# A change to a kernel

A Trainium2 kernel in raw Bass. Each change is traced through the code before it is run; then its result is given, and at the end why.

## The inputs

From the reference program:

~~~python
D_MODEL = 1024
BATCH = 1
SEQ = 256
DEPTH = 2
CHUNK = 64
N_MIXERS = 2
N_ATTN_LAYERS = (DEPTH + 1) // 2
N_REC_LAYERS = DEPTH // 2
N_HEADS = 16
HEAD_DIM = D_MODEL // N_HEADS
LEFT_CHUNKS = 8
BAND_CHUNKS = LEFT_CHUNKS + 1
BAND = BAND_CHUNKS * CHUNK
MAX_REL_DIST = 128
N_REL = 2 * MAX_REL_DIST + 1
NEG_INF = -1e30
D_RNN = D_MODEL
N_RG_BLOCKS = 8
RG_BLOCK = D_RNN // N_RG_BLOCKS
CONV_WIDTH = 4
RG_C = 8.0
D_FF = 4 * D_MODEL
RMS_EPS = 1e-6
N_A = DEPTH // 2
N_B = DEPTH - N_A
PLE_DIM = 256
RWKV_HEAD = 64
RWKV_HEADS = D_MODEL // RWKV_HEAD
DECAY_LORA = 64
ICLR_LORA = 64
GN_EPS = 64e-5
DIFF_HEAD = 64
DIFF_HEADS = D_MODEL // (2 * DIFF_HEAD)
ROPE_DIMS = DIFF_HEAD // 4
ROPE_THETA = 500000.0
Q_BLOCK = 128
NORM_EPS = 1e-6
SUBLN_EPS = 1e-5
_drawn_inputs = setup_inputs
def setup_inputs(seed=0):
    out = dict(first_inputs(seed))
    for name, value in second_inputs(seed + 1).items():
        if name != "x":
            out[name + "_2"] = value
    return out
def setup_inputs(seed=0):
    import zlib
    import numpy as np
    out = dict(_drawn_inputs(seed))
    spreads = {}
    factors = {'rec_b_ga': 8.0,
     'rec_b_gx': 8.0,
     'norm_post_2': 3.445,
     'a_lnx_g_2': 4.387,
     'a_lnx_b_2': 3.594,
     'kv_norm_2': 4.99,
     'b_subln_2': 6.981,
     'ple_norm_2': 3.707}
    for name, (base, spread) in spreads.items():
        noise = np.random.default_rng([zlib.crc32(name.encode()), seed]).standard_normal(out[name].shape)
        drawn = base * np.exp(spread * noise) if base else spread * noise
        out[name] = jnp.asarray(drawn.astype(out[name].dtype))
    for name, factor in factors.items():
        out[name] = (out[name] * factor).astype(out[name].dtype)
    return out
~~~

## The kernel

This version passes the check below. Parts that the changes do not touch are left out, as marked.

~~~python
from contextlib import ExitStack
import numpy as np
import concourse.bass as bass
from concourse import mybir
ALU = mybir.AluOpType
ACT = mybir.ActivationFunctionType
F32 = mybir.dt.float32
F32R = mybir.dt.float32r
AX = mybir.AxisListType
P = 128
SEQ, D = 256, 1024
NT, KT = SEQ // P, D // P
HALF = 512
HEADS, HD = 16, 64
EPS = 1e-6
# ... lines 16 to 22 stand in the diff
    SPLITS.append(SPLITS[-1] + (_m // 4 not in PLAIN))
COLS = ["norm_mix0", "norm_mix1", "norm_mlp0", "norm_mlp1", "b_in_x", "b_in_y", "conv_w0", "conv_w1", "conv_w2",
        "conv_w3", "conv_b", "b_ga", "b_gx", "a_param", "norm_pre0", "norm_pre1", "kv_norm",
        "mu0", "mu1", "mu2", "mu3", "mu4", "mu5"]
ROWS = ["b_o", "norm_final", "w0", "a0", "k_k", "k_a", "r_k", "lnx_g", "lnx_b", "norm_post0", "ple_norm0",
        "subln", "norm_post1", "ple_norm1"]
CONSTS = {}
_at = 0
# ... lines 31 to 35 left out
def shape_constants():
# ... lines 37 to 49 left out
    k = np.arange(SEQ)[None, :]
    put("causal", np.concatenate([np.where(k <= P + r, 0, -1e30), np.where(s <= r, 0, -1e30)], 1))
    inv = np.float32(500000.0) ** (-np.arange(0, 16, 2, dtype=np.float32) / np.float32(16))
    ang = (np.arange(SEQ, dtype=np.float32)[:, None] * inv.astype(np.float32)[None, :]).astype(np.float32)
# ... lines 54 to 58 left out
    return c
def build(nc, x, w, cols, rows, consts, relt, lora1, lora2, pT, lam, out):
    with ExitStack() as ctx:
        def sb(name, shape):
            return ctx.enter_context(nc.sbuf_tensor(name, shape, F32))
        def sem(name):
            return ctx.enter_context(nc.semaphore(name))
        ring = sb("ring", [P, RING, PIECE])
# ... lines 67 to 73 stand in the diff
        row = sb("row", [P, 5, D])
        con = sb("con", [P, N_CONSTS])
        small = sb("small", [P, 1024])
        psum = ctx.enter_context(nc.psum_tensor("psum", [P, 8, HALF], F32))
        def C(name):
            a, n = CONSTS[name]
            return con[:, a:a + n]
        ident = C("ident")
# ... lines 82 to 89 left out
        def view(off, *dims):
            n = int(np.prod(dims))
            assert off + n <= ARENA, (off, dims)
            return shaped(arena[:, off:off + n], dims)
        def place_r(name, off, n):
            assert off + n <= ARENA
# ... lines 96 to 109 left out
        S = 2048
# ... lines 111 to 125 left out
        (T_H0, T_Q, T_K, T_O, T_H1, T_N2, T_H3, T_N5, T_BET, T_KAP, T_RH, T_KH, T_YA, T_H6, T_H7, T_KB, T_QB, T_OB,
         T_H8) = range(19)
        SPLIT_T = {T_H0, T_O, T_H1, T_N2, T_H3, T_YA, T_H6, T_H7, T_OB, T_H8}
        BANK_OF, ACT_BANKS, DVE_BANKS, PREVIOUS, _last = [], [0], [0], [], {}
        for _i in range(T_H8 + 1):
# ... lines 131 to 156 left out
        def evacuate(eng, inst, b, dst, gain=None):
# ... lines 158 to 161 left out
            if gain is None:
                dd = dst[:, 2 * b:2 * b + 2, :]
                ins = nc.scalar.copy(dd, filling(g)) if on_act else nc.vector.tensor_copy(dd, filling(g))
# ... lines 165 to 172 left out
        def evacuate_high(act, inst, *pairs, between=None):
            for b in range(4):
                g = 4 * inst + b
                act.wait_ge(tp_filled, g + 1)
                for dst, gain in pairs:
                    if gain is None:
                        ins = nc.scalar.copy(dst[:, 2 * b:2 * b + 2, :], filling(g))
# ... lines 180 to 205 left out
        engines = {}
# ... lines 207 to 216 left out
        lor_landed, lam_landed = sem("lor_landed"), sem("lam_landed")
# ... lines 218 to 220 left out
        proj_act, proj_dve, kk_raw, kk_sq, kk_var, kk_root, kk_unit, k_ready, beta_kap, khat, bonus = (
            sem(n) for n in ("proj_act", "proj_dve", "kk_raw", "kk_sq", "kk_var", "kk_root", "kk_unit", "k_ready",
                             "beta_kap", "khat", "bonus"))
        xg_high, xg_low, hg_ready, h_tile0 = sem("xg_high"), sem("xg_low"), sem("hg_ready"), sem("h_tile0")
        part_sq, part_gain, h_half, gate_gain = sem("part_sq"), sem("part_gain"), sem("h_half"), sem("gate_gain")
        core_filled, core_dve, core_act, core_pool = ([sem(f"{n}{b}") for b in range(2)] for n in
                                                      ("core_filled", "core_dve", "core_act", "core_pool"))
        state_filled, state_ready, ys_filled, y_sq, y_var, y_root, y_ready, bv_ready, y_cent = (
            sem(n) for n in ("state_filled", "state_ready", "ys_filled", "y_sq", "y_var", "y_root", "y_ready",
                             "bv_ready", "y_cent"))
        e_act, gate_act, ge_ready = sem("e_act"), sem("gate_act"), sem("ge_ready")
        kv_act, kv_dve, roped, lam_sum, lam_exp, comb_ready, o_act, o_sq, o_var, o_root, od_ready = (
            sem(n) for n in ("kv_act", "kv_dve", "roped", "lam_sum", "lam_exp", "comb_ready", "o_act", "o_sq", "o_var",
                             "o_root", "od_ready"))
        qn, kn, vn = (view(i * S, NT, D) for i in (0, 1, 2))
        qT, kT = view(3 * S, KT, SEQ), view(4 * S, KT, SEQ)
        on = view(5 * S, NT, D)
# ... lines 238 to 241 left out
        XH, XL, XBH, XBL = (shaped(place_r(name, at * S, S), (KT, SEQ)) for name, at in
                            (("x_high", 10), ("x_low", 11), ("xb_high", 6), ("xb_low", 7)))
        xT2, xTb2 = (XH, XL), (XBH, XBL)
        def junk_at(i):
            return view((5 if i < 6 else 8) * S, NT, D)
# ... lines 247 to 250 left out
        zr, zz = view(0, 4, SEQ), view(1024, 4, SEQ)
        zh, zl = (shaped(place_r(name, at * S, S), (2, 4, SEQ)) for name, at in (("zz_high", 1), ("zz_low", 2)))
        def used_piece(eng, m):
            eng.wait_ge(piece_used, m + 1)
        def used(eng, n):
            used_piece(eng, 4 * n + 3)
# ... lines 257 to 263 left out
        def transposed(pe, inst):
            return lambda i: bank_out(pe, 4 * inst + i)
        def pe_chunk(pe, n, c, lhs, banks_free, ready=None):
            for i in range(4):
# ... lines 268 to 271 left out
                if i == 0 and banks_free is not None:
                    banks_free(pe, c)
                for t in range(NT):
                    tt = slice(t * P, (t + 1) * P)
                    for j in range(2):
                        k = 2 * i + j
                        if n in PLAIN:
                            pairs = ((lhs[:, k, tt], raw(m, 2, HALF)[:, j, :]),)
                        else:
                            pairs = parts([x_[:, k, tt] for x_ in lhs], (high(m, 2, HALF)[:, j, :], low(m, 2, HALF)[:, j, :]))
# ... lines 282 to 285 left out
        def pe_linear(pe, first, chunks, lhs, banks_free=None, ready=None):
            for c in range(chunks):
                pe_chunk(pe, first + c, c, lhs, banks_free, ready if c == 0 else None)
        def pe_feature_tile(pe, m, out, ready=None):
            piece_ready(pe, m)
            for k in range(KT):
                if ready is not None and k % 2 == 0:
                    ready(k // 2)
                for q, (a, b) in enumerate(parts((high(m, KT, P)[:, k, :], low(m, KT, P)[:, k, :]), [x_[:, k, :] for x_ in xT2])):
                    ins = nc.tensor.matmul(out, a, b, start=(k == 0 and q == 0), stop=(k == KT - 1 and q == 2))
            ins.then_inc(piece_used, 1)
        xn = view(0, NT, D)
        xb = view(2 * S, KT, SEQ + 3)
        yg, xc, rg, ig, aa, th, bb_, hs = (view(i * S, KT, SEQ) for i in (4, 5, 6, 7, 8, 9, 0, 1))
# ... lines 300 to 302 left out
        vN, kap, bet, kN = (view(i * S, NT, D) for i in (0, 1, 2, 3))
        Pd, Pi, Pp, aN, rN = (view(i * S, NT, D) for i in (4, 5, 6, 7, 8))
        gN, tmp1, tmp2, sg = view(9 * S, NT, D), view(9 * S, NT, D), view(10 * S, NT, D), view(11 * S, NT, D)
        yN = rN
        KR = view(4 * S, KT, 2, SEQ)
        bT, khT = view(6 * S, KT, SEQ), view(7 * S, KT, SEQ)
        xTs = view(XT, KT, SEQ + 1)
        dT = view(14 * S, KT, SEQ)
        xm = [view(13 * S, KT, SEQ), view(12 * S, KT, SEQ)]
        xn5 = view(4 * S, NT, D)
        lora2_sb = view(8 * S, 2, D)
        lora1_sb = view(9 * S, 2, KT, 64)
        lt = view(10 * S, 2, SEQ)
# ... lines 316 to 320 left out
        XX = [view(WORK + 4864 * b + 3584, 4, P) for b in range(2)]
        BV = [view(WORK + 4864 * b + 4096, 4, 64) for b in range(2)]
        WU = [view(WORK + 4864 * b + 4352, 4, P) for b in range(2)]
        Sg = [None] + [view(WORK + 512 * g, KT, 64) for g in range(3)]
        stmp = view(2 * S, KT, 64)
        xg = view(9 * S, KT, SEQ)
        bonus_v = row[:, 0:2, :]
        bon = little(32).rearrange("p (t h) -> p t h", t=NT)
# ... lines 329 to 338 stand in the diff
        hg = view(2 * S, NT, D)
        DVE_AT = {s_: i for i, s_ in enumerate(["x0", "x1", "x2", "x3", 1, 2, 3, 4, 5, 6, 7, 8, 9, 11])}
        ACT_AT = {s_: i for i, s_ in enumerate([2, 3, 4, 6, 8, 10, 11])}
        PE_AT = {s_: i for i, s_ in enumerate(["x0", "x1", "x2", "x3"] + list(range(1, 12)))}
        def core_wait(eng, sems, table, pp, b, step):
            eng.wait_ge(sems[b], pp * len(table) + table[step] + 1)
        kD, vD, qD, gD = (view(i * S, NT, D) for i in (0, 1, 2, 3))
        kDT, qDT, oD, oD2 = view(4 * S, KT, SEQ), view(5 * S, KT, SEQ), view(6 * S, NT, D), view(7 * S, NT, D)
# ... lines 347 to 364 left out
        def attention_act(act, split_until):
            for hh in range(HEADS + 1):
# ... lines 367 to 374 left out
                if hh >= 1:
# ... lines 376 to 379 left out
                    nc.scalar.copy(sbuf_pt[:, g % 2, :], psum[:, 6 + g % 2, 0:384]).then_inc(pt_copied, 1)
        def mlp_act(act, m, split_until):
# ... lines 382 to 393 left out
            split_until(min(w2_piece(m, 7, 3) + 1 + AHEAD, 4 * W_RKVG))
# ... lines 395 to 402 left out
        def mlp_dve(dve, settle, m, i):
# ... lines 404 to 418 left out
            for t in range(NT):
                for c in range(2):
                    part = h[:, t, c * HALF:(c + 1) * HALF]
# ... lines 422 to 425 left out
        def mlp_pe(pe, m, inst):
            for kind, c in mlp_order():
                for f in range(4):
                    if kind == 1:
                        if c >= 2 and f % 2 == 0:
                            pe.wait_ge(z_relu, 16 * m + 2 * (c - 2) + f // 2 + 1)
                        pe_feature_tile(pe, w1_piece(m, c, f), psum[:, 4 + 2 * (c % 2) + f // 2, (f % 2) * SEQ:(f % 2 + 1) * SEQ],
                                        transposed(pe, inst) if c == 0 and f == 0 else None)
                    else:
# ... lines 435 to 437 left out
                        for t in range(NT):
                            for half in range(2):
                                hf = slice(half * HALF, (half + 1) * HALF)
# ... lines 441 to 451 left out
        def _(sp):
# ... lines 453 to 455 left out
            for m in range(4 * W_TILES):
# ... lines 457 to 471 left out
        def _(pool):
            made = [0]
            def low_until(until):
                for m in range(made[0], until):
                    if m // 4 not in PLAIN:
                        pool.wait_ge(high_made, SPLITS[m] + 1)
                        nc.gpsimd.tensor_tensor(low(m), raw(m), read(high(m)), ALU.subtract).then_inc(low_made, 1)
                made[0] = until
            def load_row(r):
                pool.dma_start(row[:, r % 5, :], bass.AP(rows.tensor, r * D, [[0, P], [1, D]])).then_inc(row_landed[r % 5], 16)
            for r in range(5):
                load_row(r)
            low_until(20)
# ... lines 485 to 489 left out
            low_until(4 * W_RKVG)
            pool.wait_ge(h_ready, 3)
            pool.dma_start(lora1_sb, lora1).then_inc(lor_landed, 16)
            pool.dma_start(lora2_sb[0:64], lora2).then_inc(lor_landed, 16)
# ... lines 494 to 500 left out
            for j in range(2):
                hl = slice(j * HALF, (j + 1) * HALF)
                pool.wait_ge(kk_unit, j + 1)
                nc.gpsimd.tensor_tensor(bet[:, :, hl], kap[:, :, hl], aN[:, :, hl], ALU.mult).then_inc(pool_step, 1)
                pool.wait_ge(pool_step, 2 + 2 * j)
                nc.gpsimd.tensor_tensor(bet[:, :, hl], bet[:, :, hl], Pi[:, :, hl], ALU.mult).then_inc(pool_step, 1)
                pool.wait_ge(pool_step, 3 + 2 * j)
                nc.gpsimd.tensor_tensor(kap[:, :, hl], kap[:, :, hl], Pp[:, :, hl], ALU.mult).then_inc(beta_kap, 1)
                pool.wait_ge(proj_dve, j + 1)
                nc.gpsimd.tensor_tensor(kN[:, :, hl], kN[:, :, hl], Pi[:, :, hl], ALU.mult).then_inc(khat, 1)
            pool.wait_ge(kk_unit, 2)
            load_row(9)
            pool.wait_ge(proj_act, 4)
            pool.wait_ge(bonus, 2)
            nc.gpsimd.tensor_tensor(bonus_v.rearrange("p t (h d) -> p t h d", d=HD), vN.rearrange("p t (h d) -> p t h d", d=HD),
                                    bon.unsqueeze(3).broadcast_to([P, NT, HEADS, HD]), ALU.mult).then_inc(bv_ready, 1)
            for pp in range(4):
                for b in range(2):
                    core_wait(pool, core_dve, DVE_AT, pp, b, "x3")
                    nc.gpsimd.tensor_tensor(U[b][:, :, 0, :], U[b][:, :, 1, :], ident.unsqueeze(1).broadcast_to([P, 4, P]),
# ... lines 521 to 532 stand in the diff
            pool.dma_start(lamb, bass.AP(lam.tensor, 0, [[0, P], [64, 4], [1, 64]])).then_inc(lam_landed, 16)
            pool.wait_ge(con_landed, 16)
            cosb = C("cos").rearrange("p (t f) -> p t f", t=NT).unsqueeze(2).broadcast_to([P, NT, 16, 8])
# ... lines 536 to 544 stand in the diff
                    ins = nc.gpsimd.tensor_tensor(rt[d], s0, s1, ALU.mult)
                ins.then_inc(pool_step, 1)
                n += 1
                pool.wait_ge(pool_step, n)
# ... lines 549 to 561 stand in the diff
            engines["act"] = act
            steps = [0]
            def settle(ins):
                steps[0] += 1
                ins.then_inc(act_step, 1)
                act.wait_ge(act_step, steps[0])
            def moments(i, src=h, tiles_ready=None):
                for t in range(NT):
# ... lines 570 to 576 left out
            LAST = 4 * W_TILES
            def split_until(until):
                for m in range(made[0], min(until, LAST)):
                    if m // 4 not in PLAIN:
# ... lines 581 to 583 left out
                        nc.scalar.copy(high(m), raw(m)).then_inc(high_made, 1)
                made[0] = max(made[0], until)
            def split_for(n):
                split_until(4 * n + 4 + AHEAD)
# ... lines 588 to 591 left out
            for c, (dst, half) in enumerate(QKV):
                split_for(W_QKV + c)
                used(act, W_QKV + c)
                act.wait_ge(rstd_ready, 1)
                nc.scalar.activation(dst[:, 0, half * HALF:(half + 1) * HALF], psum[:, 2 * (c % 2), :], ACT.Copy,
# ... lines 597 to 602 left out
            split_for(W_O + 1)
# ... lines 604 to 614 left out
            for i in range(4):
                used_piece(act, 4 * W_GATES + i)
                for j in range(2):
                    f = 2 * i + j
                    nc.scalar.activation(rg[:, f, :], psum[:, 4 + i % 2, j * SEQ:(j + 1) * SEQ], ACT.Sigmoid,
                                         bias=c8("b_ga")[:, f:f + 1])
                    ins = nc.scalar.activation(ig[:, f, :], psum[:, 6 + i % 2, j * SEQ:(j + 1) * SEQ], ACT.Sigmoid,
# ... lines 622 to 637 left out
            for i in range(4):
                split_until(4 * W_RO + 2 * i)
                used_piece(act, 4 * W_INY + 2 * i + 1)
                for j in range(2):
                    f = 2 * i + j
                    ins = nc.scalar.activation(yg[:, f, :], psum[:, i, j * SEQ:(j + 1) * SEQ], ACT.Gelu_apprx_tanh,
                                               bias=c8("b_in_y")[:, f:f + 1])
                ins.then_inc(y_read, 1)
                if i >= 2:
# ... lines 647 to 649 left out
                    nc.scalar.copy(XBH[:, u, :], og[:, u, :]).then_inc(og_high, 1)
            split_until(4 * W_RO + 8)
            split_for(W_RO + 1)
# ... lines 653 to 656 left out
            for i, src in ((4, h), (5, hg)):
                for t in range(NT):
# ... lines 659 to 662 left out
                    ins = nc.scalar.activation(view((i + 1) * S, NT, D)[:, t, :], src[:, t, :], ACT.Square,
# ... lines 664 to 668 left out
            for b in ODD_EVEN(T_N5)[0]:
                evacuate(act, T_N5, b, xTs[:, :, 1:SEQ + 1], c8("norm_pre0"))
            def pair_out(c):
                return psum[:, 2 * (c % 2):2 * (c % 2) + 2, :]
            def projected(c, dst):
                used(act, W_RKVG + c)
                nc.scalar.copy(dst[:, :, (c % 2) * HALF:(c % 2 + 1) * HALF], pair_out(c)).then_inc(proj_act, 1)
            def key_norm(j):
                hl = slice(j * HALF, (j + 1) * HALF)
                act.wait_ge(kk_raw, j + 1)
                nc.scalar.activation(tmp1[:, :, hl], kap[:, :, hl], ACT.Square).then_inc(kk_sq, 1)
# ... lines 680 to 683 left out
            nc.scalar.activation(lt[0:64, 0, :], psum[0:64, 4, 0:SEQ], ACT.Tanh).then_inc(lora_out, 1)
            act.wait_ge(lora_filled, 2)
            nc.scalar.copy(lt[0:64, 1, :], psum[0:64, 5, 0:SEQ]).then_inc(lora_out, 1)
# ... lines 687 to 701 left out
            nc.scalar.copy(pc.rearrange("p f g -> p (f g)"), psum[:, 4, 0:32]).then_inc(last_read, 1)
# ... lines 703 to 706 left out
            for pp in range(4):
                for s_ in (2, 3, 4, 6, 8, 10, 11):
                    for b in range(2):
# ... lines 710 to 712 left out
                        if s_ == 2:
                            act.wait_ge(core_pool[b], pp + 1)
                            nc.scalar.copy(U[b][:, :, 1, :], four(1))
                            ins = nc.scalar.copy(BV[b], psum[:, B + 3, 0:256].rearrange("p (q n) -> p q n", q=4))
                        elif s_ == 3:
                            nc.scalar.copy(U[b][:, :, 1, :], four(1))
                            ins = nc.scalar.copy(XX[b], four(2))
                        elif s_ == 4:
                            ins = nc.scalar.copy(XX[b], four(2))
                        elif s_ in (6, 8):
                            ins = nc.scalar.copy(XX[b], four(1))
                        elif s_ == 10:
                            ins = nc.scalar.activation(WU[b], four(1), ACT.Copy, scale=-1.0)
                        else:
                            nc.scalar.copy(MN[:, f, 0:3, :].rearrange("p g i -> p (g i)"), psum[:, B + 2, 0:192])
                            nc.scalar.copy(MN[:, f, 3:5, :].rearrange("p g i -> p (g i)"), psum[:, B + 3, 0:128])
                            dst = yN[:, :, 2 * f * HD:(2 * f + 2) * HD].rearrange("p t (h d) -> p h t d", d=HD)
                            ins = nc.scalar.copy(dst, psum[:, B, 0:256].rearrange("p (h t d) -> p h t d", h=2, t=NT))
# ... lines 731 to 733 left out
            for q in range(2):
                u = slice(4 * q, 4 * q + 4)
                nc.scalar.copy(XBH[:, u, :], xg[:, u, :]).then_inc(xg_high, 1)
                split_until(4 * W_RKVG + 26 + 6 * q)
# ... lines 738 to 741 left out
            for j in range(2):
                split_for(W_RKVG + 6 + j)
                used(act, W_RKVG + 6 + j)
                nc.scalar.activation(gN[:, :, j * HALF:(j + 1) * HALF], pair_out(j), ACT.Silu).then_inc(proj_act, 1)
# ... lines 746 to 748 left out
            def square_half(src, c, t, e):
                nc.scalar.activation(view(8 * S, NT, D)[:, t, c * HALF:(c + 1) * HALF], src, ACT.Square,
                                     accum_out=pss[e][:, c, t:t + 1]).then_inc(part_sq, 1)
            def out_norm(i, first, e_n):
                for c in range(2):
                    split_for(first + c)
                    used(act, first + c)
                    square_half(pair_out(c)[:, 0], c, 0, 2 * e_n)
# ... lines 757 to 781 stand in the diff
            act.wait_ge(lam_sum, 1)
            nc.scalar.activation(lame, lams, ACT.Exp).then_inc(lam_exp, 1)
            act.wait_ge(rstd_ready, 9)
            for c, dst in enumerate((kD, vD, qD, gD)):
                for j in range(2):
                    split_for(W_KV + 2 * c + j)
                    used(act, W_KV + 2 * c + j)
                    hl = slice(j * HALF, (j + 1) * HALF)
                    if c < 3:
                        ins = nc.scalar.activation(dst[:, 0, hl], pair_out(j)[:, 0], ACT.Copy, scale=rstd[:, 16:17])
                    else:
                        for t in range(NT):
                            ins = nc.scalar.activation(dst[:, t, hl], pair_out(j)[:, t], ACT.Silu,
                                                       scale=rstd[:, 16 + t:17 + t])
                    ins.then_inc(kv_act, 1)
# ... lines 797 to 802 stand in the diff
                src = psum[:, 2 * g:2 * g + 2, :].rearrange("p b (h t d) -> p (b h) t d", h=2, t=NT)
                nc.scalar.activation(dst, src, ACT.Square).then_inc(o_sq, 1)
            def heads_root(g):
                act.wait_ge(o_var, g + 1)
                u = slice(4 * g, 4 * g + 4)
                nc.scalar.activation(rt_y[:, :, u], vr_y[:, :, u], ACT.Sqrt).then_inc(o_root, 1)
            for hh in range(HEADS + 2):
                split_until(min(4 * W_OUT_B + 6 + hh, 4 * W_OUT_B + 8))
# ... lines 811 to 819 left out
                if hh >= 3 and hh % 2 == 1:
                    g = (hh - 3) // 2
                    act.wait_ge(pt_filled, HEADS + g + 1)
                    if g >= 2:
                        act.wait_ge(pv_done, HEADS + g - 1)
                    nc.scalar.copy(pt2[:, g % 2, :], psum[:, 6 + g % 2, 0:384]).then_inc(pt_copied, 1)
            heads_root(0)
            heads_square(1)
# ... lines 828 to 834 stand in the diff
            steps = [0]
            def settle(ins):
                steps[0] += 1
                ins.then_inc(dve_step, 1)
                dve.wait_ge(dve_step, steps[0])
            def rms(i, n=D, eps=EPS):
                dve.wait_ge(stat_sum, i + 1 if i < 6 else i - 1)
                nc.vector.tensor_scalar(var[:, 2 * i:2 * i + 2], ss[:, 2 * i:2 * i + 2], 1.0 / n, eps, ALU.mult,
# ... lines 843 to 846 left out
            def residual(first, chunks=2):
                for c in range(chunks):
                    used(dve, first + c)
                    for t in range(NT):
                        part = h[:, t, c * HALF:(c + 1) * HALF]
# ... lines 852 to 856 left out
            for c, (dst, half) in enumerate(QKV):
                used(dve, W_QKV + c)
                nc.vector.tensor_scalar(dst[:, 1, half * HALF:(half + 1) * HALF], psum[:, 2 * (c % 2) + 1, :],
# ... lines 860 to 917 left out
            for i in range(4):
                used_piece(dve, 4 * W_INX + 2 * i + 1)
                for j in range(2):
                    f = 2 * i + j
                    ins = nc.vector.tensor_scalar(xb[:, f, 3:], psum[:, i, j * SEQ:(j + 1) * SEQ],
# ... lines 923 to 925 left out
                for tap in range(4):
                    wc = c8(f"conv_w{tap}")
                    for j in range(2):
                        f = 2 * i + j
                        src, o = xb[:, f, tap:tap + SEQ], xc[:, f, :]
# ... lines 931 to 975 left out
            nc.vector.tensor_scalar(var[:, 10:12], r45, 1.0 / D, EPS, ALU.mult, ALU.add).then_inc(stat_var, 1)
# ... lines 977 to 984 left out
            def mix(i):
                name = MIXES[i]
                if name == "r":
                    used(dve, W_RKVG + 1)
                if name == "g":
                    dve.wait_ge(bonus, 2)
                for k in range(KT):
                    if i == 0 and k % 2 == 0:
                        b = k // 2
                        if b in ODD_EVEN(T_N5)[1]:
                            evacuate(dve, T_N5, b, xTs[:, :, 1:SEQ + 1], c8("norm_pre0"))
                        bank_out(dve, 4 * T_N5 + b)
                        settle(nc.vector.tensor_tensor(dT[:, k:k + 2, :], xTs[:, k:k + 2, 0:SEQ], xTs[:, k:k + 2, 1:SEQ + 1],
                                                       ALU.subtract))
                    ins = nc.vector.scalar_tensor_tensor(out=mixture[name][:, k, :], in0=dT[:, k, :],
                                                         scalar=c8(f"mu{MU[name]}")[:, k:k + 1],
                                                         in1=xTs[:, k, 1:SEQ + 1], op0=ALU.mult, op1=ALU.add)
# ... lines 1002 to 1011 left out
            for i, (dst, name) in enumerate(((sg, "w0"), (aN, "a0"))):
                r_ = row_of(name)
                dve.wait_ge(lora2_filled, i + 1)
                nc.vector.tensor_tensor(dst, four_banks, r_.unsqueeze(1).broadcast_to([P, NT, D]), ALU.add).then_inc(lora2_read, 1)
# ... lines 1016 to 1020 left out
            for j in range(2):
                hl = slice(j * HALF, (j + 1) * HALF)
                over = lambda r_: r_[:, hl].unsqueeze(1).broadcast_to([P, NT, HALF])
                heads = lambda a: a[:, :, hl].rearrange("p t (h d) -> p t h d", d=HD)
                per_head = lambda a: a.unsqueeze(3).broadcast_to([P, NT, 8, HD])
                dve.wait_ge(proj_act, j + 1)
                nc.vector.tensor_tensor(kap[:, :, hl], kN[:, :, hl], over(row_of("k_k")), ALU.mult).then_inc(kk_raw, 1)
                dve.wait_ge(sig_ready, 2)
                for t in range(NT):
                    ins = nc.vector.scalar_tensor_tensor(out=tmp2[:, t, hl], in0=aN[:, t, hl], scalar=1.0,
                                                         in1=row_of("k_a")[:, hl], op0=ALU.subtract, op1=ALU.mult)
                settle(ins)
                nc.vector.scalar_tensor_tensor(out=kN[:, :, hl], in0=tmp2[:, :, hl], scalar=1.0, in1=kN[:, :, hl],
# ... lines 1034 to 1043 left out
            for j in range(2):
                hl = slice(j * HALF, (j + 1) * HALF)
                heads = lambda a: a[:, :, hl].rearrange("p t (h d) -> p t h d", d=HD)
                used(dve, W_RKVG + 4 + j)
# ... lines 1048 to 1050 left out
                nc.vector.tensor_tensor(rN[:, :, hl], pr, Pd[:, :, hl], ALU.mult)
                nc.vector.tensor_tensor(tmp1[:, :, hl], pr, kN[:, :, hl], ALU.mult).then_inc(proj_dve, 1)
                dve.wait_ge(proj_dve, j + 1)
                settle(nc.vector.tensor_tensor(tmp1[:, :, hl], tmp1[:, :, hl],
                                               row_of("r_k")[:, hl].unsqueeze(1).broadcast_to([P, NT, HALF]), ALU.mult))
# ... lines 1056 to 1123 left out
            both = lambda r_: r_.unsqueeze(1).broadcast_to([P, NT, D])
# ... lines 1125 to 1128 left out
            dve.wait_ge(proj_act, 6)
            nc.vector.tensor_tensor(yN, yN, gN, ALU.mult).then_inc(y_ready, 1)
            def add_normed(i, e):
                dve.wait_ge(part_sq, 4 * e + 4)
                rows2 = slice(2 * i, 2 * i + 2)
                settle(nc.vector.tensor_tensor(ss[:, rows2], pss[e][:, 0, :], pss[e][:, 1, :], ALU.add))
                nc.vector.tensor_scalar(var[:, rows2], ss[:, rows2], 1.0 / D, EPS, ALU.mult, ALU.add).then_inc(stat_var, 1)
# ... lines 1136 to 1138 left out
                for c in range(2):
                    hl = slice(c * HALF, (c + 1) * HALF)
                    for t in range(NT):
                        ins = nc.vector.scalar_tensor_tensor(out=h[:, t, hl], in0=posted[:, t, hl],
                                                             scalar=rstd[:, 2 * i + t:2 * i + t + 1], in1=h[:, t, hl],
                                                             op0=ALU.mult, op1=ALU.add)
                    ins.then_inc(h_half if c == 0 else h_ready, 1)
            def out_gain(i, first, e_n, name):
                g_ = row_of(name)
                for c in range(2):
                    hl = slice(c * HALF, (c + 1) * HALF)
                    used(dve, first + c)
                    for t in (1, 0):
                        if t == 0:
                            dve.wait_ge(part_sq, 8 * e_n + 2 * c + 1)
                        nc.vector.tensor_tensor(posted[:, t, hl], psum[:, 2 * c + t, :], g_[:, hl], ALU.mult).then_inc(part_gain, 1)
                dve.wait_ge(part_gain, 4 * e_n + 4)
                add_normed(i, 2 * e_n)
            def embed_dve(i, e_n, T, name):
                evacuate_low(dve, T, (XH, XL, None))
                dve.wait_ge(e_act, e_n + 1)
                g_ = row_of(name)
# ... lines 1161 to 1167 stand in the diff
                add_normed(i, 2 * e_n + 1)
            evacuate_low(dve, T_YA, (XH, XL, None))
            out_gain(6, W_OUT_A, 0, "norm_post0")
            dve.wait_ge(h_ready, 6)
            embed_dve(7, 0, T_H6, "ple_norm0")
            dve.wait_ge(h_ready, 7)
            evacuate_low(dve, T_H7, (XBH, XBL, c8("kv_norm")), (XH, XL, c8("norm_pre1")))
            dve.wait_ge(lam_landed, 16)
# ... lines 1176 to 1182 left out
            for c, dst in enumerate((kD, vD, qD)):
                for j in range(2):
                    used(dve, W_KV + 2 * c + j)
                    nc.vector.tensor_scalar(dst[:, 1, j * HALF:(j + 1) * HALF], psum[:, 2 * j + 1, :], rstd[:, 17:18], None,
# ... lines 1187 to 1190 left out
            def heads_var(g):
                dve.wait_ge(o_sq, g + 1)
                u = slice(4 * g, 4 * g + 4)
                settle(nc.vector.tensor_reduce(vr_y[:, :, u], oD2[:, :, g * HALF:(g + 1) * HALF].rearrange(
                    "p t (h d) -> p t h d", d=P), AX.X, ALU.add))
                nc.vector.tensor_scalar(vr_y[:, :, u], vr_y[:, :, u], 1.0 / P, 1e-5, ALU.mult, ALU.add).then_inc(o_var, 1)
            def heads_norm(g):
                dve.wait_ge(o_root, g + 1)
                u, hl = slice(4 * g, 4 * g + 4), slice(g * HALF, (g + 1) * HALF)
                settle(nc.vector.reciprocal(rs_y[:, :, u], rt_y[:, :, u]))
                dst = oD[:, :, hl].rearrange("p t (h d) -> p h t d", d=P)
# ... lines 1202 to 1205 left out
                nc.vector.scalar_tensor_tensor(out=oD[:, :, hl], in0=oD[:, :, hl], scalar=1.0 - LAM0, in1=gD[:, :, hl],
                                               op0=ALU.mult, op1=ALU.mult).then_inc(od_ready, 1)
# ... lines 1208 to 1237 left out
            out_gain(9, W_OUT_B, 1, "norm_post1")
            dve.wait_ge(h_ready, 8)
            embed_dve(10, 1, T_H8, "ple_norm1")
        @block.tensor
        def _(pe):
# ... lines 1243 to 1249 left out
            pe_linear(pe, W_QKV, 6, xT2, qkv_free, transposed(pe, T_H0))
# ... lines 1251 to 1283 left out
            pe_linear(pe, W_O, 2, xT2, None, transposed(pe, T_O))
# ... lines 1285 to 1289 left out
            for i in range(4):
                for j in range(2):
                    pe_feature_tile(pe, 4 * W_INX + 2 * i + j, psum[:, i, j * SEQ:(j + 1) * SEQ],
                                    transposed(pe, T_N2) if i == 0 and j == 0 else None)
            for i in range(4):
# ... lines 1295 to 1299 left out
                for j in range(2):
                    f = 2 * i + j
                    nc.tensor.matmul(psum[:, 4 + i % 2, j * SEQ:(j + 1) * SEQ], gw[:, 0, j, :], xc[:, f, :], start=True, stop=True)
                    ins = nc.tensor.matmul(psum[:, 6 + i % 2, j * SEQ:(j + 1) * SEQ], gw[:, 0, 2 + j, :], xc[:, f, :], start=True, stop=True)
                ins.then_inc(piece_used, 1)
            for i in range(4):
                pe.wait_ge(x_read, i + 1)
                for j in range(2):
                    pe_feature_tile(pe, 4 * W_INY + 2 * i + j, psum[:, i, j * SEQ:(j + 1) * SEQ])
            pe_linear(pe, W_RO, 2, xTb2, lambda pe, c: pe.wait_ge(y_read, 2 * c + 2), lambda i: pe.wait_ge(og_low, i // 2 + 1))
# ... lines 1310 to 1315 left out
            def rkv_free(pe, c):
                if c >= 2:
                    pe.wait_ge(proj_act, c - 1)
            def project(name, c):
                pe_chunk(pe, W_RKVG + c, c, mixture[name], rkv_free, mixed(name) if c % 2 == 0 else None)
            def decay_banks(i):
                for t in range(NT):
                    for half in range(2):
                        ins = nc.tensor.matmul(psum[:, 4 + 2 * t + half, :], lt[0:64, i, t * P:(t + 1) * P],
                                               lora2_sb[0:64, i, half * HALF:(half + 1) * HALF], start=True, stop=True)
                ins.then_inc(lora2_filled, 1)
            project("k", 0)
            pe.wait_ge(lor_landed, 32)
            evacuated(pe, T_N5)
            for i, name in enumerate(("w", "a")):
                mixed(name)(3)
                for k in range(KT):
                    ins = nc.tensor.matmul(psum[0:64, 4 + i, 0:SEQ], lora1_sb[:, i, k, :], mixture[name][:, k, :],
# ... lines 1334 to 1344 left out
            for t in range(NT):
                for half in range(2):
                    ins = nc.tensor.matmul(psum[:, 4 + 2 * t + half, :], C("tri_incl"), sg[:, t, half * HALF:(half + 1) * HALF],
# ... lines 1348 to 1365 left out
            pe.wait_ge(proj_act, 4)
# ... lines 1367 to 1466 left out
            pe.wait_ge(state_ready, 3)
            for g in (1, 2, 3):
                t, c = g // 2, g % 2
                for hh in range(HEADS):
                    f, p0 = hh // 2, HD * (hh % 2)
                    ins = nc.tensor.matmul(psum[64 * c:64 * c + 64, 4 + 2 * t + hh % 2, f * 64:(f + 1) * 64],
                                           KR[p0:p0 + HD, f, 1, t * P + 64 * c:t * P + 64 * c + 64], Sg[g][p0:p0 + HD, f, :],
                                           start=True, stop=True)
# ... lines 1475 to 1499 stand in the diff
                    pe.wait_ge(kv_act, c - 1)
# ... lines 1501 to 1506 stand in the diff
            pe_transposes(pe, T_QB, qD)
            evacuated(pe, T_QB)
            pe.wait_ge(kv_act, 8)
            for hh in range(HEADS + 4):
                if hh < HEADS:
                    if hh >= 2:
                        pe.wait_ge(sc_read, HEADS + hh - 1)
                    p0, f = HD * (hh % 2), hh // 2
                    q, k = qDT[p0:p0 + HD, f, :], kDT[p0:p0 + HD, f, :]
                    nc.tensor.matmul(psum[:, 4 + hh % 2, 0:256], q[:, P:2 * P], k, start=True, stop=True)
# ... lines 1517 to 1522 stand in the diff
                    v = vD[:, :, g * P:(g + 1) * P]
                    nc.tensor.matmul(o[:, 0], pt[:, 256:384], v[:, 0], start=True, stop=True)
                    nc.tensor.matmul(o[:, 1], pt[:, 0:128], v[:, 0], start=True, stop=False)
                    nc.tensor.matmul(o[:, 1], pt[:, 128:256], v[:, 1], start=False, stop=True).then_inc(pv_done, 1)
                if 3 <= hh < HEADS + 3 and hh % 2 == 1:
                    g = (hh - 3) // 2
                    pe.wait_ge(comb_ready, g + 1)
                    if g >= 2:
                        pe.wait_ge(pt_copied, HEADS + g - 1)
                    for j in range(3):
                        ins = nc.tensor.transpose(psum[:, 6 + g % 2, j * P:(j + 1) * P], sd[:, (2 * g) % 4, j * P:(j + 1) * P], ident)
# ... lines 1534 to 1540 stand in the diff
    def cols_tile(wm, c):
        tiles.append(wm[:, c * HALF:(c + 1) * HALF].reshape(KT, P, HALF).transpose(1, 0, 2).reshape(P, 4096))
    def rows_tile(wm, c):
        tiles.append(wm[c * HALF:(c + 1) * HALF].reshape(4, P, D).transpose(1, 0, 2).reshape(P, 4096))
    def feature_tiles(wm, c):
        tiles.append(wm[:, c * HALF:(c + 1) * HALF].reshape(KT, P, 4, P).transpose(1, 2, 0, 3).reshape(P, 4096))
    def mlp(m):
        w1, w2 = f("mlp_w1")[m], f("mlp_w2")[m]
        feature_tiles(w1, 0)
        for c in range(1, 8):
# ... lines 1551 to 1559 stand in the diff
    for c in (0, 2, 4, 1, 3, 5):
        cols_tile(qkv, c)
    for c in range(2):
        cols_tile(f("attn_w_o")[0], c)
    mlp(0)
    for c in range(2):
        feature_tiles(f("rec_w_in")[0], c)
    gates = np.stack([f(n)[0].reshape(4, 2, P, P) for n in ("rec_w_ga", "rec_w_gx")], 1)
    tiles.append(np.stack([gates, gates], 1).transpose(4, 0, 1, 2, 3, 5).reshape(P, 4096))
    for c in (2, 3):
        feature_tiles(f("rec_w_in")[0], c)
    for c in range(2):
        cols_tile(f("rec_w_o")[0], c)
    mlp(1)
# ... lines 1574 to 1589 stand in the diff
    b_in, cw, mu = f("rec_b_in")[0], f("rec_conv_w")[0], f("a_mu_2")[0]
    vals = {"norm_mix0": f("norm_mix")[0], "norm_mix1": f("norm_mix")[1], "norm_mlp0": f("norm_mlp")[0],
            "norm_mlp1": f("norm_mlp")[1], "b_in_x": b_in[:D], "b_in_y": b_in[D:], "conv_b": f("rec_conv_b")[0],
            "b_ga": f("rec_b_ga")[0].reshape(-1), "b_gx": f("rec_b_gx")[0].reshape(-1), "a_param": f("rec_a_param")[0],
            "norm_pre0": f("norm_pre_2")[0], "norm_pre1": f("norm_pre_2")[1], "kv_norm": f("kv_norm_2")}
    vals |= {f"conv_w{i}": cw[i] for i in range(4)} | {f"mu{i}": mu[i] for i in range(6)}
    cols = np.stack([col(vals[n]) for n in COLS], 1)
    rv = {"b_o": f("rec_b_o")[0], "norm_final": f("norm_final"), "w0": f("a_w0_2")[0], "a0": f("a_a0_2")[0],
# ... lines 1598 to 1606 left out
    pT = f("p_2")[:, 0].transpose(0, 2, 1).reshape(2, 2, P, SEQ).transpose(2, 0, 1, 3)
    lam = f("b_lambda_2")[0].reshape(1, 256)
    x = f("x")[0]
    return {"x": x, "w": w, "cols": cols, "rows": rows, "consts": shape_constants(), "relt": relt, "lora1": lora1,
            "lora2": lora2, "pT": pT, "lam": lam}
def kernel(**inputs):
# ... lines 1613 to 1617 left out
    out = nc.dram_tensor("out", (SEQ, D), F32, kind="ExternalOutput").ap()
    build(nc, **aps, out=out)
    r = run_bass_kernel_spmd(nc, [arrays], core_ids=[0])
    return r.results[0]["out"].reshape(1, SEQ, D)
~~~

## The check

Each version is built for the chip and then run in the instruction-level simulator with its race detector on. The run must end, and the outputs must be finite and agree with the reference within bounds. A version can fail by a data race, a semaphore race, a deadlock, NaN or inf, wrong values, a read of memory that it has not written, or a refusal by the build. The simulator fills memory that was never written with NaN and refuses most reads of bytes that still belong to an earlier tile.

## Change 1, to the kernel above

~~~diff
--- before.py
+++ after.py
@@ -16,7 +16,7 @@
 PIECE = 1024
 RING = 8
 W_QKV, W_O, W_MLP0, W_INX, W_GATES, W_INY, W_RO, W_MLP1 = 0, 6, 8, 24, 26, 27, 29, 31
-W_RKVG, W_OUT_A, W_PLE0, W_KV, W_QG, W_OUT_B, W_PLE1, W_TILES = 47, 55, 57, 60, 64, 68, 70, 73
+W_RKVG, W_PLE0, W_OUT_A, W_GATE0, W_KV, W_QG, W_PLE1, W_OUT_B, W_GATE1, W_TILES = 47, 55, 56, 58, 60, 64, 68, 69, 71, 73
 PLAIN = {W_GATES, W_PLE0, W_PLE1} | set(range(W_RKVG, W_RKVG + 6))
 SPLITS = [0]
 for _m in range(4 * W_TILES):
@@ -67,7 +67,7 @@
         ring_r = nc.alloc_sbuf_tensor_at("ring_r", [P, RING, PIECE], F32R, offset=nc.sbuf_base - 4 * RING * PIECE,
                                          align_bytes=32)
         h = sb("h", [P, NT, D])
-        ARENA = 32800
+        ARENA = 34816
         arena = sb("arena", [P, ARENA])
         arena_base = nc.sbuf_base - 4 * ARENA
         col = sb("col", [P, len(COLS), KT])
@@ -329,10 +329,10 @@
         pc = little(32).rearrange("p (f g) -> p f g", f=KT)
         nrm = [[little(16).rearrange("p (t h) -> p t h", t=NT) for _ in range(2)] for _ in range(2)]
         mu_y, vr_y, rt_y, rs_y = (little(32).rearrange("p (t h) -> p t h", t=NT) for _ in range(4))
-        eN, ge = view(4 * S, NT, D), view(5 * S, NT, D)
+        eN, ge = [view(4 * S, NT, D), view(32768, NT, D)], view(5 * S, NT, D)
         pss = [little(4).rearrange("p (c t) -> p c t", c=2) for _ in range(4)]
         posted = view(6 * S, NT, D)
-        pT_sb = view(7 * S, 2, SEQ)
+        pT_sb = [view(7 * S, 2, SEQ), view(8 * S + 1024, 2, SEQ)]
         MIXES = ["k", "w", "a", "v", "r", "g"]
         MU = {"r": 0, "k": 1, "v": 2, "g": 3, "w": 4, "a": 5}
         mixture = {"k": xm[0], "w": view(4 * S, KT, SEQ), "a": view(5 * S, KT, SEQ), "v": xm[1], "r": xm[0], "g": xg}
@@ -521,12 +521,12 @@
                                             ALU.add).then_inc(core_pool[b], 1)
             for q in range(2):
                 pool.wait_ge(xg_high, q + 1)
+                if q == 0:
+                    pool.dma_start(pT_sb[0], pT[:, 0]).then_inc(lor_landed, 16)
                 u = slice(4 * q, 4 * q + 4)
                 nc.gpsimd.tensor_tensor(XBL[:, u, :], xg[:, u, :], read(XBH[:, u, :]), ALU.subtract).then_inc(xg_low, 1)
                 low_until(4 * W_RKVG + 26 + 6 * q)
             low_until(4 * W_PLE0)
-            used(pool, W_RKVG + 7)
-            pool.dma_start(pT_sb, pT[:, 0]).then_inc(lor_landed, 16)
             pool.wait_ge(y_ready, 1)
             for r in range(10, 14):
                 load_row(r)
@@ -536,9 +536,11 @@
             sinb = C("sin").rearrange("p (t f) -> p t f", t=NT).unsqueeze(2).broadcast_to([P, NT, 16, 8])
             n = 5
             for i, (a, count) in enumerate(((kD, 2), (qD, 6))):
-                low_until(4 * (W_QG if i == 0 else W_OUT_B))
+                low_until(4 * (W_QG if i == 0 else W_PLE1))
                 pool.wait_ge(kv_act, count)
                 pool.wait_ge(kv_dve, count)
+                if i == 0:
+                    pool.dma_start(pT_sb[1], pT[:, 1]).then_inc(lor_landed, 16)
                 v = a.rearrange("p t (s d) -> p t s d", d=64)
                 x1, x2 = v[:, :, :, 0:8], v[:, :, :, 8:16]
                 for d, s0, s1 in ((0, x1, cosb), (1, x2, sinb), (2, x2, cosb), (3, x1, sinb)):
@@ -549,13 +551,11 @@
                 nc.gpsimd.tensor_tensor(x1, rt[0], rt[1], ALU.subtract)
                 nc.gpsimd.tensor_tensor(x2, rt[2], rt[3], ALU.add).then_inc(roped, 1)
                 pool.wait_ge(roped, i + 1)
-            low_until(4 * W_PLE1)
+            low_until(4 * W_GATE1)
             pool.wait_ge(kv_act, 8)
             sl = ROWS.index("subln")
             pool.wait_ge(row_landed[sl % 5], 16 * (sl // 5 + 1))
             nc.gpsimd.tensor_tensor(gD, gD, row[:, sl % 5, :].unsqueeze(1).broadcast_to([P, NT, D]), ALU.mult).then_inc(gate_gain, 1)
-            pool.wait_ge(od_ready, 2)
-            pool.dma_start(pT_sb, pT[:, 1]).then_inc(lor_landed, 16)
             low_until(4 * W_TILES)
         @block.scalar
         def _(act):
@@ -757,25 +757,27 @@
                     act.wait_ge(part_gain, 4 * e_n + 2 * c + 1)
                     square_half(pair_out(c)[:, 1], c, 1, 2 * e_n)
                 post_root(i)
-            def embed(i, tile, e_n, T):
+            def embedding(tile, e_n):
                 split_for(tile)
                 used(act, tile)
                 for c in range(2):
-                    ins = nc.scalar.copy(eN[:, :, c * HALF:(c + 1) * HALF], pair_out(c))
+                    ins = nc.scalar.copy(eN[e_n][:, :, c * HALF:(c + 1) * HALF], pair_out(c))
                 ins.then_inc(e_act, 1)
+            def embed(i, tile, e_n, T):
                 evacuate_high(act, T, (XH, None))
                 for c in range(2):
-                    split_for(tile + 1 + c)
-                    used(act, tile + 1 + c)
+                    split_for(tile + c)
+                    used(act, tile + c)
                     hl = slice(c * HALF, (c + 1) * HALF)
                     nc.scalar.activation(ge[:, :, hl], pair_out(c), ACT.Sigmoid).then_inc(gate_act, 1)
                     act.wait_ge(ge_ready, 2 * e_n + c + 1)
                     for t in range(NT):
                         square_half(ge[:, t, hl], c, t, 2 * e_n + 1)
                 post_root(i)
+            embedding(W_PLE0, 0)
             evacuate_high(act, T_YA, (XH, None))
             out_norm(6, W_OUT_A, 0)
-            embed(7, W_PLE0, 0, T_H6)
+            embed(7, W_GATE0, 0, T_H6)
             act.wait_ge(h_ready, 7)
             evacuate_high(act, T_H7, (XBH, c8("kv_norm")), (XH, c8("norm_pre1")))
             moments(8)
@@ -797,6 +799,7 @@
             for inst, dst in ((T_KB, kDT), (T_QB, qDT)):
                 for b in ODD_EVEN(inst)[0]:
                     evacuate(act, inst, b, dst)
+            embedding(W_PLE1, 1)
             def heads_square(g):
                 act.wait_ge(pv_done, HEADS + 4 * g + 4)
                 dst = oD2[:, :, g * HALF:(g + 1) * HALF].rearrange("p t (h d) -> p h t d", d=P)
@@ -828,7 +831,7 @@
             heads_root(1)
             evacuate_high(act, T_OB, (XH, None))
             out_norm(9, W_OUT_B, 1)
-            embed(10, W_PLE1, 1, T_H8)
+            embed(10, W_GATE1, 1, T_H8)
         @block.vector
         def _(dve):
             engines["dve"] = dve
@@ -1161,7 +1164,7 @@
                 for c in range(2):
                     dve.wait_ge(gate_act, 2 * e_n + c + 1)
                     hl = slice(c * HALF, (c + 1) * HALF)
-                    nc.vector.tensor_tensor(ge[:, :, hl], ge[:, :, hl], eN[:, :, hl], ALU.mult).then_inc(ge_ready, 1)
+                    nc.vector.tensor_tensor(ge[:, :, hl], ge[:, :, hl], eN[e_n][:, :, hl], ALU.mult).then_inc(ge_ready, 1)
                     dve.wait_ge(ge_ready, 2 * e_n + c + 1)
                     settle(nc.vector.tensor_tensor(posted[:, :, hl], ge[:, :, hl],
                                                    g_[:, hl].unsqueeze(1).broadcast_to([P, NT, HALF]), ALU.mult))
@@ -1475,25 +1478,28 @@
             ins.then_inc(ys_filled, 1)
             for j in range(2):
                 pe_chunk(pe, W_RKVG + 6 + j, j, xTb2, None, (lambda i: pe.wait_ge(xg_low, i // 2 + 1)) if j == 0 else None)
-            pe.wait_ge(y_ready, 1)
-            def embed_pe(tile, e_n, T):
+            def embedding_pe(tile, e_n, banks_free):
                 pe.wait_ge(lor_landed, 48 + 16 * e_n)
-                pe.wait_ge(part_sq, 8 * e_n + 4)
-                pe.wait_ge(part_gain, 4 * e_n + 4)
                 for c in range(2):
+                    banks_free(c)
                     for k in range(2):
                         m = 4 * tile + 2 * c + k
                         piece_ready(pe, m)
                         for t in range(NT):
-                            ins = nc.tensor.matmul(psum[:, 2 * c + t, :], pT_sb[:, k, t * P:(t + 1) * P],
+                            ins = nc.tensor.matmul(psum[:, 2 * c + t, :], pT_sb[e_n][:, k, t * P:(t + 1) * P],
                                                    raw(m)[:, c * HALF:(c + 1) * HALF], start=(k == 0), stop=(k == 1))
                         ins.then_inc(piece_used, 1)
+            def gate_pe(tile, e_n, T):
                 pe_transposes(pe, T, h, h_halves(pe, 6 + 2 * e_n))
-                pe.wait_ge(e_act, e_n + 1)
-                pe_linear(pe, tile + 1, 2, xT2, None, transposed(pe, T))
+                pe.wait_ge(part_sq, 8 * e_n + 4)
+                pe.wait_ge(part_gain, 4 * e_n + 4)
+                pe_linear(pe, tile, 2, xT2, None, transposed(pe, T))
+            embedding_pe(W_PLE0, 0, lambda c: pe.wait_ge(proj_act, 5 + c))
+            pe.wait_ge(y_ready, 1)
             pe_transposes(pe, T_YA, yN)
+            pe.wait_ge(e_act, 1)
             pe_linear(pe, W_OUT_A, 2, xT2, None, transposed(pe, T_YA))
-            embed_pe(W_PLE0, 0, T_H6)
+            gate_pe(W_GATE0, 0, T_H6)
             pe_transposes(pe, T_H7, h, h_halves(pe, 7))
             def kvqg_free(pe, c):
                 if c >= 2:
@@ -1501,6 +1507,9 @@
                     pe.wait_ge(kv_dve, min(c - 1, 6))
             for c in range(8):
                 pe_chunk(pe, W_KV + c, c, xTb2 if c < 4 else xT2, kvqg_free, transposed(pe, T_H7) if c == 0 else None)
+            def gate_free(c):
+                pe.wait_ge(kv_act, 7 + c)
+            embedding_pe(W_PLE1, 1, gate_free)
             pe.wait_ge(roped, 1)
             pe_transposes(pe, T_KB, kD)
             pe.wait_ge(roped, 2)
@@ -1517,6 +1526,8 @@
                     nc.tensor.matmul(psum[:, 4 + hh % 2, 256:384], q[:, 0:P], k[:, 0:P], start=True, stop=True).then_inc(sc_done, 1)
                 if hh >= 5 and hh % 2 == 1:
                     g = (hh - 5) // 2
+                    if g == 0:
+                        pe.wait_ge(e_act, 2)
                     pe.wait_ge(pt_copied, HEADS + g + 1)
                     pt = pt2[:, g % 2, :]
                     o = psum[:, g // 2, :].rearrange("p (h t d) -> p h t d", t=NT, d=P)[:, g % 2]
@@ -1534,7 +1545,7 @@
                     ins.then_inc(pt_filled, 1)
             pe_transposes(pe, T_OB, oD, lambda b: pe.wait_ge(od_ready, b // 2 + 1))
             pe_linear(pe, W_OUT_B, 2, xT2, None, transposed(pe, T_OB))
-            embed_pe(W_PLE1, 1, T_H8)
+            gate_pe(W_GATE1, 1, T_H8)
 def layout(inp):
     f = lambda n: np.ascontiguousarray(np.asarray(inp[n]))
     tiles = []
@@ -1551,9 +1562,10 @@
             feature_tiles(w1, c)
             rows_tile(w2, c - 1)
         rows_tile(w2, 7)
-    def ple(i):
+    def ple_embed(i):
         half = f("ple_w_2")[i].reshape(2, P, D).transpose(1, 0, 2).reshape(P, 2048)
         tiles.append(np.concatenate([half, half], 1))
+    def ple_gate(i):
         for c in range(2):
             cols_tile(f("ple_gate_2")[i], c)
     qkv = f("attn_w_qkv")[0]
@@ -1574,16 +1586,18 @@
     for j in (1, 2, 0, 3):
         for c in range(2):
             cols_tile(f("a_w_in_2")[0, j], c)
+    ple_embed(0)
     for c in range(2):
         cols_tile(f("a_w_out_2")[0], c)
-    ple(0)
+    ple_gate(0)
     for c in range(4):
         cols_tile(f("kv_w_2"), c)
     for c in range(4):
         cols_tile(f("b_w_in_2")[0], c)
+    ple_embed(1)
     for c in range(2):
         cols_tile(f("b_w_out_2")[0], c)
-    ple(1)
+    ple_gate(1)
     assert len(tiles) == W_TILES
     w = np.stack(tiles).reshape(W_TILES, P, 4, PIECE).transpose(0, 2, 1, 3).reshape(4 * W_TILES, P, PIECE)
     col = lambda v: v.reshape(KT, P).T
~~~

### Trace

1. The hunks in order.
 - Tile map: W_PLE0=55, W_OUT_A=56, W_GATE0=58, W_KV=60, W_PLE1=68, W_OUT_B=69, W_GATE1=71, W_TILES=73.
 - ARENA grows from 32800 to 34816 floats.
 - eN becomes two buffers, at 4S and 32768; pT_sb becomes two, at 7S and 8S+1024 (S=2048).
 - Pool: the DMA into pT_sb[0] moves into the xg loop at q==0, and `used(pool, W_RKVG + 7)` goes away.
 - Pool: the DMA into pT_sb[1] moves after kv_act/kv_dve ≥ 2, and the wait on od_ready goes away; low_until limits are renamed.
 - ACT: embed splits into embedding (banks 0-3 to eN, e_act) and embed (gate).
 - ACT: embedding(W_PLE1, 1) runs after the T_QB evacuations; the last call takes W_GATE1.
 - DVE: reads eN[e_n].
 - PE: embed_pe splits into embedding_pe and gate_pe; new waits on proj_act 5+c, e_act 1, kv_act 7+c, e_act 2.
 - layout: ple splits into ple_embed and ple_gate.

2. Tile order. RKVG holds 47..54, ple_embed(0) is 55, out_a 56-57, ple_gate(0) 58-59, kv 60-63, b_w_in 64-67, ple_embed(1) 68, out_b 69-70, ple_gate(1) 71-72. The total is 73, matching the constants and the PE order: embedding 55, W_OUT_A, W_GATE0, W_KV..67, embedding 68, W_OUT_B, W_GATE1. PLAIN names W_PLE0 and W_PLE1, and embedding_pe reads `raw(m)`; the gates are split. This agrees.

3. Space. Growth is 2016 floats, 8064 bytes per partition. The printed parts are ring 32768, h 8192, arena 139264, col 736, row 20480 and small 4096, in all 205536 bytes, plus con of N_CONSTS floats, whose definition is left out. Against the roughly 208 KiB (212992) that the Trainium skill's SBUF page gives as usable, 7456 bytes remain for con, that is 1864 floats. Printed constants are ident 128, causal 384, cos 16, sin 16 and a tri_incl; the rest is unseen, so no total can be formed. view(32768, NT, D) ends at 34816, exactly ARENA, so the assert holds.

4. Does the moved DMA into pT_sb[0] hit live bytes? Its target is `view(7 * S, 2, SEQ)`, arena floats 14336..14847. The arrays named there include XBL: `("xb_high", 6), ("xb_low", 7)` through `place_r(name, at * S, S)`, so XBL has offset 14336 and length 2048, in (KT, SEQ). XBL[:, 0:2, :] covers floats 14336..14847, the same bytes as pT_sb[0].

5. Who writes XBL around that DMA? The Pool loop, q=0: `pool.wait_ge(xg_high, q + 1)` passes at 1; `pool.dma_start(pT_sb[0], pT[:, 0]).then_inc(lor_landed, 16)`; then u = 0:4 and `tensor_tensor(XBL[:, u, :], xg[:, u, :], read(XBH[:, u, :]), ALU.subtract).then_inc(xg_low, 1)`. That instruction writes floats 14336..15359. Between the two there is no wait on lor_landed; the only waiter printed for this increment is PE at 48. The DMA is asynchronous: the Trainium skill's DMA page gives the completion semaphore as the ordering an author has. The compute write to XBL and the DMA write to pT_sb[0] are therefore unordered on the same 512 floats of every partition.

6. Could a removed wait have been the guard? Previously `used(pool, W_RKVG + 7)` held the DMA until piece 4*54+3 was used, meaning that both chunks of the g projection had read XBL. That guard is gone. PE now runs `pe_chunk(pe, W_RKVG + 6 + j, j, xTb2, ...)` with xTb2 = (XBH, XBL); tiles 53 and 54 are outside PLAIN (47..52, 26, 55, 68), so `parts` is given the split operands and the low array. Its ready wait is `xg_low, i // 2 + 1`, which says nothing of the DMA. So PE's reads of XBL[:, 0:2] are unordered with the DMA as well.

7. Does any alias rescue this, for example place_r returning other memory? Its body is partly left out, but the printed head takes an arena offset and asserts `off + n <= ARENA`, and xz buffers such as zz_high at 1S use it the same way. The printed argument is 7*S. The overlap stands.

8. What of the values? If the DMA lands first, the subtraction overwrites pT_sb[0], and embedding_pe, after lor_landed ≥ 48, multiplies low-part residues in place of p. If it lands last, the g projection takes p as the low part of xg. One of the two consumers is wrong on any schedule, unless the DMA happened to land between PE's last XBL read and the embedding matmul. Nothing demands that window.

9. PSUM for embedding 0: banks 2c and 2c+1 are written after proj_act 5+c, which ACT raises after `gN ... pair_out(j)` reads them. W_OUT_A waits e_act 1, after ACT copied all four banks. gate_pe waits part_sq 4 and part_gain 4 before tile 58. This closes.

10. PSUM for embedding 1: c=0 waits kv_act 7 (banks 0-1 read by Silu), c=1 waits 8. DVE's reads of the q banks ended by kv_dve 6, which chunk 7 waited for in kvqg_free (min(6, 6)). The first PV write, g=0 at hh=5, waits e_act 2. The banks of T_KB sit in unseen lines, so that part stays open.

11. moments(8) precedes kv_act on ACT, and the 8S write of square_half in out_norm(9) follows the embedding by data dependence. The rope temporaries rt are in left-out lines. eN[1] has its first write by embedding(…, 1) before DVE's read, which waits e_act 2.

12. Weighing. The overlap of pT_sb[0] with XBL[:, 0:2, :] is certain from printed offsets: a DMA write beside a Pool write and PE reads that no semaphore orders. Wrong values would follow from the same cause, but the race detector meets the unordered accesses first. Space and unseen banks are only possibilities. The forecast is a data race in SBUF.

Verdict before the run: it fails with a data race (chance of passing: 3 in 100).

### Result

The version failed with a data race.

~~~text
RaceCondition: Single-core race (core 0)
WRITE(xb_low_54) without proper synchronization with prior op WRITE(arena) that updates lor_landed to 48, but this WRITE only waited on lor_landed >= 32. The prior op is SDMA packets on SWDGE queue 0 (qPoolDynamic) engines 0,1,2,3,4,5,6,7,8,9,10,11,12,13,14,15 (#12 on engine 0).
Prior Instruction I-1074 :  PL DMACopy wait:S[xg_high]>=1 out=[dt.float32@arena_set+14336:[[34816, 128], [1, 512]]] in=[dt.float32@pT_set:[[1024, 128], [1, 512]]] queue=qPoolDynamic mode=Copy oob_is_err=True cce_op=AluOpType.bypass single_packet=False ant_dge_precooked=False  update:S[lor_landed]+=16
Current Instruction I-1075 :  PL TensorTensor out=[dt.float32r@xb_low_54_set:[[2048, 128], [1, 1024]]] in=[dt.float32@arena_set+18432:[[34816, 128], [1, 1024]], dt.float32@xb_high_53_set:[[2048, 128], [1, 1024]]] op=AluOpType.subtract  update:S[xg_low]++1
~~~

## Trying a fix

Step 5 found this fault. I-1074 is the `pT_sb[0]` DMA at arena 14336, raising `lor_landed` from 32 to 48; I-1075 is the `XBL` subtraction, xb_low_54, covering those bytes while ordered only after 32. A separate home for `pT_sb[0]` cures it.

~~~diff
--- before.py
+++ after.py
@@ -333,5 +333,5 @@
         pss = [little(4).rearrange("p (c t) -> p c t", c=2) for _ in range(4)]
         posted = view(6 * S, NT, D)
-        pT_sb = [view(7 * S, 2, SEQ), view(8 * S + 1024, 2, SEQ)]
+        pT_sb = [view(34304, 2, SEQ), view(8 * S + 1024, 2, SEQ)]
         MIXES = ["k", "w", "a", "v", "r", "g"]
         MU = {"r": 0, "k": 1, "v": 2, "g": 3, "w": 4, "a": 5}
~~~

Floats 34304..34815 lie above the old ARENA of 32800, so only `eN[1]` shares them. ACT writes `eN[1]` after `used(act, W_PLE1)`, behind PE's embedding 0 reads, and the early DMA stays. Space is unchanged: 34304 + 512 equals 34816. Left open are left-out users of 4S when `eN[0]` is written earlier, rope temporaries near `pT_sb[1]`, and the banks of T_KB; these are likely clear. Chance of passing: 80 in 100.

The patched version passed the check.

The run confirms that moving `pT_sb[0]` to floats 34304 to 34815 ends the reported race; the patched version was not run on a chip. The patch cures the fault: the two writes share no byte, and no wait was added. It gives up neither the early DMA nor any space. The forecast's "likely clear" for 4S, the rope temporaries and T_KB's banks was a guess at left-out lines, and the pass bears it out for the simulator.

## Why change 1 failed

The deciding rule is from the Trainium skill's DMA page: a DMA's data has landed only at its full completion count, so Pool's program order did not put the copy before the subtract. In the passing kernel `used(pool, W_RKVG + 7)` held the DMA until the g projection had finished reading XBL. A chip could lose p or corrupt the low part of xg; this was not run.

The trace in hindsight. The forecast was right, by the reported cause. Step 4 found the shared floats, step 5 decided it with the missing wait, and step 6 identified the removed guard; these three hold.

Step 7 rested on the partly left-out `place_r`; the message fits its reading, since it sets a write to `xb_low_54` against the write to the arena. Step 3's open space total is settled: the failing version built, and ARENA is the same in the patched version. Steps 10 and 11 left unseen bank and rope lines open; the patched version keeps the second embedding and passes, which settles them for the simulator only. The run showed no second fault behind the first.

To carry over. When a DMA is issued earlier and a wait such as `used(pool, W_RKVG + 7)` goes with the move, work out the destination's float range and list every alias of it. Each compute access to that float range through an alias, on any engine, must be ordered either before the new issue point or after the DMA's completion, as by a wait for its full completion count, and the range may not be written through an alias between the landing and the last read of the copied data.
